# A change to a kernel

A Trainium2 kernel in raw Bass for eight cores. Each change is traced through the code before it is run; then its result is given, and at the end why.

## The inputs

From the reference program:

~~~python
D_MODEL = 1024
BATCH = 4
SEQ = 4096
DEPTH = 1
N_META = 16
CONV_WIDTH = D_MODEL
CONV_KERNEL = 31
POOL_WIDTH = D_MODEL
POOL_WINDOWS = (2, 4, 8, 16)
N_POOL_GROUPS = len(POOL_WINDOWS)
POOL_GROUP_DIM = POOL_WIDTH // N_POOL_GROUPS
N_BRANCHES = 2
D_FF = int(math.ceil(8 * D_MODEL / 3 / 256) * 256)
D_IN = 2 * CONV_WIDTH + POOL_WIDTH + N_BRANCHES * D_MODEL
RMS_EPS = 1e-6
LN_EPS = 1e-5
kernel_name = "hybrid_conv_pool_gated_encoder_block"
def setup_inputs(seed: int = 0) -> dict:
    key = jax.random.key(seed)
    ks = jax.random.split(key, 24)
    f32 = jnp.float32
    L, D = DEPTH, D_MODEL
    def nrm(k, shape, fan_in):
        return jax.random.normal(k, shape, f32) * (fan_in ** -0.5)
    def gain(k, shape):
        return 1.0 + 0.05 * jax.random.normal(k, shape, f32)
    return {
        "x": jax.random.normal(ks[0], (BATCH, SEQ, D), f32),
        "meta_tokens": jax.random.normal(ks[1], (N_META, D), f32),
        "g_mix": gain(ks[2], (L, D)),
        "w_in": nrm(ks[3], (L, D, D_IN), D),
        "b_gate": 0.02 * jax.random.normal(ks[4], (L, N_BRANCHES * D), f32),
        "w_dw": nrm(ks[5], (L, CONV_KERNEL, CONV_WIDTH), CONV_KERNEL),
        "b_dw": 0.02 * jax.random.normal(ks[6], (L, CONV_WIDTH), f32),
        "ln_g": gain(ks[7], (L, CONV_WIDTH)),
        "ln_b": 0.02 * jax.random.normal(ks[8], (L, CONV_WIDTH), f32),
        "w_conv_out": nrm(ks[9], (L, CONV_WIDTH, D), CONV_WIDTH),
        "w_pool": nrm(ks[10], (L, N_POOL_GROUPS, POOL_GROUP_DIM, POOL_GROUP_DIM), POOL_GROUP_DIM),
        "pool_scale": gain(ks[11], (L, POOL_WIDTH)),
        "w_pool_out": nrm(ks[12], (L, POOL_WIDTH, D), POOL_WIDTH),
        "w_o": nrm(ks[13], (L, D, D), D),
        "g_ffn": gain(ks[14], (L, D)),
        "w_ffn_gate": nrm(ks[15], (L, D, D_FF), D),
        "w_ffn_up": nrm(ks[16], (L, D, D_FF), D),
        "w_ffn_down": nrm(ks[17], (L, D_FF, D), D_FF),
        "g_final": gain(ks[18], (D,)),
    }
~~~

## The kernel

This version passes the check below.

~~~python
import collections
import numpy as np
import ml_dtypes
import concourse.bass as bass
import concourse.mybir as mybir
from concourse.bass_utils import run_bass_kernel_spmd
F32 = mybir.dt.float32
BF16 = mybir.dt.bfloat16
ALU = mybir.AluOpType
AF = mybir.ActivationFunctionType
D = 1024
KC = 8
SEQ = 4096
BATCH = 4
NMETA = 16
DFF = 2816
NFC = DFF // 128
NCORES = 8
TOK = 2048
TT = 512
NB = TOK // TT
HALO = 16
NPC = 5
PW = 416
EXT = NPC * PW
HE = EXT // 2
HP = PW // 2
NG = 16
KW = 31
WINS = (2, 4, 8, 16)
RMS_EPS = 1e-6
LN_EPS = 1e-5
NSLOT = 9
PIECES = ((0, 160), (160, 256), (416, 320), (736, 416), (1152, 448), (1600, 480))
NX = len(PIECES)
RW = TOK // 2 + 12
RWP = 1040
THIRDS = ((0, 684), (684, 684), (1368, 680))
S_W = 704
GRAN = 64
QSTRIDE = 1 << 22
PSUM_BASE = 1 << 21
(PC_BGA, PC_BGB, PC_PSC, PC_GMIX, PC_GFFN, PC_GFIN) = range(0, 48, 8)
PC_BDW, PC_LNG, PC_LNB = 48, 64, 80
PC_COLS = 96
class Prod:
    def __init__(self, sem):
        self.sem = sem
        self.count = 0
class Rec(Prod):
    def __init__(self, name, sem, is_pe=False):
        super().__init__(sem)
        self.name = name
        self.is_pe = is_pe
        self.ops = []
        self.waited = {}
class Sched:
    def __init__(self):
        self.bases = {}
        self.lw = {}
        self.rd = {}
        self.gcache = {}
    def gran(self, ap):
        name = ap.tensor.name
        if name not in self.bases:
            return ()
        key = (name, ap.offset, tuple(ap.ap), str(ap.dtype))
        g = self.gcache.get(key)
        if g is not None:
            return g
        base, row = self.bases[name]
        esz = mybir.dt.size(ap.dtype)
        prow, pcnt = [int(v) for v in list(ap.ap)[0]]
        p0 = (int(ap.offset) * esz) // row
        off = (int(ap.offset) * esz) % row
        pstep = max(1, prow * esz // row)
        quads = range(p0 // 32, (p0 + (pcnt - 1) * pstep) // 32 + 1)
        dims = [(int(s), int(c)) for (s, c) in list(ap.ap)[1:]] or [(1, 1)]
        ls, lc = dims[-1]
        span = ((lc - 1) * abs(ls) + 1) * esz
        offs = [off]
        for (s, c) in dims[:-1]:
            if s == 0 or c == 1:
                continue
            offs = [o + i * s * esz for o in offs for i in range(c)]
        gs = set()
        for o in offs:
            lo = (base + o) // GRAN
            hi = (base + o + span - 1) // GRAN + 1
            for q in quads:
                gs.update(range(lo + q * QSTRIDE, hi + q * QSTRIDE))
        g = frozenset(gs)
        self.gcache[key] = g
        return g
    def _deps(self, rg, wg, prod, val):
        deps = {}
        def upd(p, v):
            if deps.get(p, 0) < v:
                deps[p] = v
        lw, rd = self.lw, self.rd
        for g in rg:
            w = lw.get(g)
            if w is not None:
                upd(*w)
        for g in wg:
            w = lw.get(g)
            if w is not None:
                upd(*w)
            r = rd.get(g)
            if r:
                for p, v in r.items():
                    upd(p, v)
        for g in rg:
            r = rd.get(g)
            if r is None:
                rd[g] = {prod: val}
            else:
                r[prod] = val
        for g in wg:
            lw[g] = (prod, val)
            rd[g] = None
        return deps
    def _waits(self, rec, deps):
        for p, v in deps.items():
            if p is rec:
                if rec.is_pe:
                    continue
                assert v <= rec.count, "self-dependency on unsignaled op"
            if rec.waited.get(p, 0) >= v:
                continue
            rec.waited[p] = v
            rec.ops.append(("wait", p.sem, v))
    def _sets(self, reads, writes, xr, xw):
        rg = set(xr)
        for a in reads:
            rg.update(self.gran(a))
        wg = set(xw)
        for a in writes:
            wg.update(self.gran(a))
        return rg, wg
    def op(self, rec, fn, reads, writes, signal=True):
        rg, wg = self._sets(reads, writes, (), ())
        deps = self._deps(rg, wg, rec, rec.count + 1)
        self._waits(rec, deps)
        rec.ops.append(("ins", fn, signal))
        if signal:
            rec.count += 1
    def dma(self, rec, dsem, out_ap, in_ap, xr=(), xw=(), val=None):
        rg, wg = self._sets([in_ap], [out_ap], xr, xw)
        if val is None:
            val = dsem.count + 16
        deps = self._deps(rg, wg, dsem, val)
        if deps.get(dsem) == val:
            del deps[dsem]
        self._waits(rec, deps)
        rec.ops.append(("dma", out_ap, in_ap, dsem.sem))
        dsem.count += 16
    def wait_prod(self, rec, prod, val=None):
        val = prod.count if val is None else val
        if val > 0 and rec.waited.get(prod, 0) < val:
            rec.waited[prod] = val
            rec.ops.append(("wait", prod.sem, val))
def replay(e, rec):
    for o in rec.ops:
        if o[0] == "wait":
            e.wait_ge(o[1], o[2])
        elif o[0] == "ins":
            r = o[1](e)
            if o[2]:
                r.then_inc(rec.sem, 1)
        else:
            e.dma_start(out=o[1], in_=o[2]).then_inc(o[3], 16)
def build_nc():
    nc = bass.Bass("TRN2", target_bir_lowering=False)
    S = Sched()
    def din(name, shape, dt=F32):
        return nc.dram_tensor(name, list(shape), dt, kind="ExternalInput")
    xp_d = din("xp", [128, KC * EXT])
    xr_d = din("xr", [NB, 128, KC * TT])
    w_in = din("w_in", [40, 128, 1024])
    w_co = din("w_conv_out", [8, 128, 1024])
    w_pl = din("w_pool", [4, 128, 512])
    w_po = din("w_pool_out", [8, 128, 1024])
    w_o = din("w_o", [8, 128, 1024])
    w_fg = din("w_ffn_gate", [NFC, 128, 1024])
    w_fu = din("w_ffn_up", [NFC, 128, 1024])
    w_fd = din("w_ffn_down", [8, 128, NFC * 128])
    pc_d = din("pc", [128, PC_COLS])
    ic_d = din("invc", [128, 32])
    em_d = din("emask", [128, 32], BF16)
    wd_d = din("wdw", [128, NG * 32])
    pm_d = din("pmask", [128, 128])
    out_d = nc.dram_tensor("out", [NB, 128, KC * TT], F32, kind="ExternalOutput")
    h1_d = nc.dram_tensor("h1d", [NB, 128, KC * TT], F32, kind="Internal")
    a_d = nc.dram_tensor("ad", [KC, 128, 2, HE], BF16, kind="Internal")
    base0 = (nc.sbuf_base + 63) // 64 * 64
    top = nc.sbuf_top
    cur = [base0]
    uid = [0]
    def at(name, shape, dt, off):
        uid[0] += 1
        t = nc.alloc_sbuf_tensor_at(f"{name}", list(shape), dt, offset=off)
        row = int(np.prod(shape[1:])) * mybir.dt.size(dt)
        assert off + row <= top, (name, off + row, top)
        S.bases[t.name] = (off, row)
        return t
    def reserve(nbytes):
        off = cur[0]
        cur[0] += (nbytes + 63) // 64 * 64
        assert cur[0] <= top, (cur[0], top)
        return off
    def alloc(name, shape, dt):
        return at(name, shape, dt, reserve(int(np.prod(shape[1:])) * mybir.dt.size(dt)))
    pc = alloc("pc_s", [128, PC_COLS], F32)
    ones = alloc("ones_s", [128, 128], F32)
    invc = alloc("invc_s", [128, 32], F32)
    emask = alloc("emask_s", [128, 32], BF16)
    eps = alloc("eps_s", [128, 2], F32)
    tmp8 = alloc("tmp8", [128, 8], F32)
    oA = reserve(KC * EXT * 2)
    oB = reserve(KC * EXT * 4)
    oM = reserve(KC * TOK * 2)
    oW = reserve(16384)
    oS = reserve(NSLOT * 2048)
    NZT = 21
    oZ = reserve(NZT * 2048)
    uT = at("uT", [128, KC, 2, HE], BF16, oA)
    psb = [at(f"psb{c}", [128, EXT], F32, oB + c * EXT * 4) for c in range(KC)]
    sqx = at("sqx", [128, KC, EXT], F32, oB)
    mT = at("mT", [128, KC, 2, TOK // 2], BF16, oM)
    slot = [at(f"wslot{i}", [128, 1024], BF16, oS + i * 2048) for i in range(NSLOT)]
    slotf = [at(f"wslotf{i}", [128, 512], F32, oS + i * 2048) for i in range(NSLOT)]
    def dof(g, h):
        return oB + (g // 2) * EXT * 4 + (2 * (g % 2) + h) * 2048
    d_sb = [[at(f"d{g}_{h}", [128, TT], F32, dof(g, h)) for h in range(2)] for g in range(NG)]
    actX = [[at(f"ax{g}_{h}", [128, TT], BF16, dof(g, h)) for h in range(2)] for g in range(NG)]
    actT = [[at(f"act{c}_{b}", [128, TT], BF16, dof(2 * c + b % 2, b // 2) + 1024) for b in range(NB)]
            for c in range(KC)]
    mrg = [[at(f"mrg{c}_{b}", [128, TT], BF16, dof(2 * c + b % 2, b // 2)) for b in range(NB)]
           for c in range(KC)]
    acc_s = at("acc_s", [128, TOK // 2], F32, oW)
    acc_q = at("acc_q", [128, TOK // 2], F32, oW + 4096)
    wdw = at("wdw_s", [128, NG, 32], F32, oW + 8192)
    pmask = at("pmask_s", [128, 128], F32, oW + 10240)
    weff = at("weff", [128, KC, 1024], BF16, oW)
    xoffs = [oM, oM + 160 * 32, oM + 416 * 32, oZ, oZ + 416 * 32, oW]
    xb = [at(f"xb{i}", [128, KC, n], F32, o) for i, ((_, n), o) in enumerate(zip(PIECES, xoffs))]
    z = oZ
    rep = [at(f"rep{i}", [128, 4, RWP], BF16, z + i * 4 * RWP * 2) for i in range(2)]
    z += 2 * 4 * RWP * 2
    cw = [at(f"cw{i}", [128, 4, 4, 32], BF16, z + i * 1024) for i in range(4)]
    z += 4096
    dsq = [at(f"dsq{i}", [128, TT], F32, z + i * 2048) for i in range(2)]
    z += 4096
    sg = [at(f"sg{i}", [128, PW], F32, z + i * PW * 4) for i in range(2)]
    z += 2 * PW * 4
    aT = [at(f"aT{i}", [128, 2, HE], BF16, z + i * EXT * 2) for i in range(2)]
    z += 2 * EXT * 2
    s1 = at("s1", [128, S_W], F32, z)
    s2 = at("s2", [128, S_W], F32, z + S_W * 4)
    z += 2 * S_W * 4
    assert z <= oZ + NZT * 2048, (z - oZ, NZT * 2048)
    zt = [at(f"zt{i}", [128, TT], F32, oZ + i * 2048) for i in range(NZT)]
    h1b = [at("h1b0", [128, KC, TT], F32, oM), at("h1b1", [128, KC, TT], F32, oM + 16384),
           at("h1b2", [128, KC, TT], F32, oZ + 16384), at("h1b3", [128, KC, TT], F32, oW)]
    sq1 = [at(f"sq1_{i}", [128, TT], F32, oZ + i * 2048) for i in range(3)]
    ac1 = [at(f"ac1_{i}", [128, TT], F32, oZ + 6144 + i * 2048) for i in range(2)]
    sgf = [at(f"sgf{i}", [128, TT], F32, oZ + 10240 + i * 2048) for i in range(3)]
    vT = at("vT", [128, KC, TOK], BF16, oA)
    foff = [oM + i * 4096 for i in range(8)] + [oW + i * 4096 for i in range(4)] + \
           [oB + i * 4096 for i in range(10)]
    fT = [at(f"fT{j}", [128, TOK], BF16, foff[j]) for j in range(NFC)]
    FDB = NFC * 128 * 2
    fdoff = [oB + 40960 + i * FDB for i in range(4)] + [oZ + 16384 + i * FDB for i in range(4)]
    assert fdoff[3] + FDB <= oM and fdoff[7] + FDB <= oZ + NZT * 2048 + 2048
    wfd = [at(f"wfd{c}", [128, NFC, 128], BF16, fdoff[c]) for c in range(KC)]
    h2b = [at("h2b0", [128, KC, TT], F32, oA), at("h2b1", [128, KC, TT], F32, oA + 16384),
           at("h2b2", [128, KC, TT], F32, oS)]
    psum = []
    for i in range(8):
        t = nc.alloc_psum_tensor(f"ps{i}", [128, 512], F32)
        S.bases[t.name] = (PSUM_BASE * GRAN + i * 2048, 2048)
        psum.append(t)
    ring = [0]
    def nb():
        b = ring[0]
        ring[0] = (b + 1) % 6
        return psum[b]
    def sem(name):
        return nc.alloc_semaphore(name)
    PE = Rec("pe", sem("s_pe"), is_pe=True)
    ACT = Rec("act", sem("s_act"))
    DVE = Rec("dve", sem("s_dve"))
    POOL = Rec("pool", sem("s_pool"))
    SP = Rec("sp", sem("s_sp"))
    def dsem(name):
        return Prod(sem(name))
    cst = dsem("d_const")
    pcs = dsem("d_pc")
    wds = dsem("d_wdw")
    pms = dsem("d_pmask")
    slot_sem = [dsem(f"d_slot{i}") for i in range(NSLOT)]
    x_sem = [dsem(f"d_x{i}") for i in range(NX)]
    rep_sem = [dsem(f"d_rep{i}") for i in range(2)]
    ad_sem = [dsem(f"d_ad{i}") for i in range(2)]
    rg_sem = [dsem(f"d_rg{i}") for i in range(2 * KC)]
    h1_sem = [dsem(f"d_h1{i}") for i in range(NB)]
    sp_sem = [dsem(f"d_sp{i}") for i in range(NB)]
    fd_sem = [dsem(f"d_fd{i}") for i in range(KC)]
    h2_sem = [dsem(f"d_h2{i}") for i in range(3)]
    out_sem = dsem("d_out")
    def mm(out, lhsT, rhs, start, stop, signal=None):
        S.op(PE, lambda e: e.matmul(out, lhsT=lhsT, rhs=rhs, start=start, stop=stop),
             [lhsT, rhs], [out], signal=stop if signal is None else signal)
    def act(out, in_, func, bias=None, scale=1.0):
        kw = {}
        reads = [in_]
        if bias is not None:
            kw["bias"] = bias
            reads.append(bias)
        if not isinstance(scale, float):
            reads.append(scale)
        S.op(ACT, lambda e: e.activation(out=out, in_=in_, func=func, scale=scale, **kw), reads, [out])
    def tt(eng, out, a, b, op):
        S.op(eng, lambda e: e.tensor_tensor(out=out, in0=a, in1=b, op=op), [a, b], [out])
    def ts(eng, out, a, s, op):
        S.op(eng, lambda e: e.tensor_scalar(out=out, in0=a, scalar1=s, scalar2=None, op0=op),
             [a] + ([] if isinstance(s, float) else [s]), [out])
    def stt(eng, out, a, s, b, op0, op1):
        S.op(eng, lambda e: e.scalar_tensor_tensor(out=out, in0=a, scalar=s, in1=b, op0=op0, op1=op1),
             [a, b] + ([] if isinstance(s, float) else [s]), [out])
    def pcc(col, c):
        return pc[:, col + c:col + c + 1]
    wl = []
    for c in range(KC):
        wl.append((f"pool{c}", w_in.ap()[16 + c], False))
    for c in range(KC):
        wl.append((f"val{c}", w_in.ap()[c], False))
        wl.append((f"gate{c}", w_in.ap()[8 + c], False))
    def wl_gate(n, c):
        wl.append((f"g{n}{c}", w_in.ap()[(24 if n == "A" else 32) + c], False))
    def wl_po(n):
        wl.append((f"po{n}", w_po.ap()[n], False))
    wl_gate("A", 0)
    wl_gate("A", 1)
    wl_gate("B", 0)
    for g in range(4):
        wl.append((f"wpl{g}", w_pl.ap()[g], True))
    wl_po(0)
    wl_po(1)
    wl_gate("B", 1)
    for n in range(2, KC):
        wl_po(n)
    for c in range(2, KC):
        wl_gate("A", c)
        wl.append((f"co{c - 2}", w_co.ap()[c - 2], False))
        wl_gate("B", c)
    wl.append(("co6", w_co.ap()[6], False))
    wl.append(("co7", w_co.ap()[7], False))
    for c in range(KC):
        wl.append((f"wo{c}", w_o.ap()[c], False))
    for j in range(NFC):
        wl.append((f"fg{j}", w_fg.ap()[j], False))
        wl.append((f"fu{j}", w_fu.ap()[j], False))
    free = collections.deque(range(NSLOT))
    wnext = [0]
    whome = {}
    def load_one():
        name, src, raw = wl[wnext[0]]
        wnext[0] += 1
        s = free.popleft()
        whome[name] = s
        dst = slotf[s][:] if raw else slot[s][:]
        S.dma(POOL, slot_sem[s], dst, src)
    def prefetch():
        while free and wnext[0] < len(wl):
            load_one()
    def w(name, k=None, n0=None, n1=None):
        s = whome[name]
        if k is None:
            return slot[s][:, n0:n1]
        return slot[s][:, k * 128:(k + 1) * 128]
    def release(*names):
        for n in names:
            free.append(whome.pop(n))
        prefetch()
    bg = collections.deque()
    def pump(n):
        for _ in range(n):
            if bg:
                bg.popleft()()
    def pump_until(done, key):
        while key not in done:
            bg.popleft()()
    def x_load(p):
        o, n = PIECES[p]
        S.dma(SP if p == 0 else POOL, x_sem[p], xb[p][:].rearrange("p k t -> p (k t)"), xp_d.ap()[:, KC * o:KC * (o + n)])
    x_load(0)
    S.dma(SP, pcs, pc[:], pc_d.ap())
    for (o, i_) in ((invc[:], ic_d.ap()), (emask[:], em_d.ap())):
        S.dma(SP, cst, o, i_, val=32)
    for p in range(NX):
        if p:
            x_load(p)
        if p < 4:
            load_one()
            load_one()
    prefetch()
    S.op(DVE, lambda e: e.memset(ones[:], 1.0 / D), [], [ones[:]])
    S.op(DVE, lambda e: e.memset(eps[:, 0:1], RMS_EPS), [], [eps[:, 0:1]])
    S.op(DVE, lambda e: e.memset(eps[:, 1:2], LN_EPS), [], [eps[:, 1:2]])
    e_rms, e_ln = eps[:, 0:1], eps[:, 1:2]
    act(tmp8[:, 0:1], e_rms, AF.Ln, bias=e_rms)
    def par(ap):
        return ap.rearrange("p (e x) -> p e x", e=2)
    def alt(ap):
        return ap.rearrange("p (x e) -> p e x", e=2)
    def s1_squares(p):
        o, n = PIECES[p]
        x = xb[p]
        sq = sqx[:, :, o:o + n]
        if p < 3:
            act(sq[:, 0:4, :], x[:, 0:4, :], AF.Square)
            tt(DVE, sq[:, 4:8, :], x[:, 4:8, :], x[:, 4:8, :], ALU.mult)
            tt(DVE, sq[:, 0:4, :], sq[:, 0:4, :], sq[:, 4:8, :], ALU.add)
            tt(DVE, sq[:, 0:2, :], sq[:, 0:2, :], sq[:, 2:4, :], ALU.add)
            tt(DVE, sq[:, 0, :], sq[:, 0, :], sq[:, 1, :], ALU.add)
            return
        eng = DVE if p == 3 else POOL
        for h in range(4):
            act(sq[:, 2 * h:2 * h + 2, :], x[:, 2 * h:2 * h + 2, :], AF.Square)
        tt(eng, sq[:, 0:2, :], sq[:, 0:2, :], sq[:, 2:4, :], ALU.add)
        tt(eng, sq[:, 4:6, :], sq[:, 4:6, :], sq[:, 6:8, :], ALU.add)
        tt(eng, sq[:, 0:2, :], sq[:, 0:2, :], sq[:, 4:6, :], ALU.add)
        tt(eng, sq[:, 0, :], sq[:, 0, :], sq[:, 1, :], ALU.add)
    def s1_norm(p):
        o, n = PIECES[p]
        st = psum[6][:, 0:n]
        mm(st, ones[:], sqx[:, 0, o:o + n], True, True)
        act(st, st, AF.Ln, bias=e_rms)
        act(psum[7][:, 0:n], st, AF.Exp, scale=-0.5)
        for k in range(KC):
            stt(DVE, uT[:, k, :, o // 2:(o + n) // 2], par(xb[p][:, k, :]), pcc(PC_GMIX, k), par(psum[7][:, 0:n]),
                ALU.mult, ALU.mult)
    def pool_tile(p, c):
        o, n = PIECES[p]
        b = nb()
        for k in range(KC):
            mm(par(b[:, 0:n]), w(f"pool{c}", k), uT[:, k, :, o // 2:(o + n) // 2], k == 0, k == KC - 1)
        act(alt(psb[c][:, o:o + n]), par(b[:, 0:n]), AF.Copy)
        if p == NX - 1:
            release(f"pool{c}")
    def tiles(ps, cs):
        for c in cs:
            for p in ps:
                pool_tile(p, c)
    s1_squares(0)
    s1_norm(0)
    s1_squares(1)
    tiles((0,), (0, 1))
    s1_norm(1)
    tiles((1,), (0, 1))
    s1_squares(2)
    tiles((0, 1), (2, 3))
    s1_norm(2)
    tiles((0, 1), (4, 5))
    s1_squares(3)
    tiles((2,), range(6))
    s1_squares(4)
    s1_norm(3)
    tiles((0, 1, 2), (6, 7))
    tiles((3,), range(2))
    s1_squares(5)
    s1_norm(4)
    tiles((3,), range(2, KC))
    tiles((4,), range(1))
    s1_norm(5)
    tiles((4,), range(1, KC))
    tiles((5,), range(KC))
    S.dma(SP, wds, wdw[:].rearrange("p g n -> p (g n)"), wd_d.ap())
    S.dma(SP, pms, pmask[:], pm_d.ap())
    win_done = set()
    def windows(c):
        g = c // 2
        wd = WINS[g]
        out = []
        for ti, (t0, n) in enumerate(THIRDS):
            lo = t0 + HALO - wd // 2
            width = n + wd - 1
            step, tgl = 1, 0
            src = psb[c][:, lo:lo + width]
            while step < wd:
                nw = width - step
                dst = (s1, s2)[tgl][:, 0:nw]
                out.append(lambda dst=dst, a=src[:, 0:nw], b=src[:, step:step + nw]:
                           tt(DVE, dst, a, b, ALU.add))
                src, width = dst, nw
                step *= 2
                tgl ^= 1
            assert width == n
            def fin(src=src, t0=t0, n=n, ti=ti):
                stt(DVE, mT[:, c, :, t0 // 2:(t0 + n) // 2], alt(src), 1.0 / wd,
                    alt(psb[c][:, HALO + t0:HALO + t0 + n]), ALU.mult, ALU.subtract)
                if ti == 2:
                    tt(DVE, tmp8[:], src[:, n - 8:n], invc[:, g * 8:(g + 1) * 8], ALU.mult)
                    tt(DVE, mT[:, c, :, TOK // 2 - 4:TOK // 2], alt(tmp8[:]),
                       alt(psb[c][:, HALO + TOK - 8:HALO + TOK]), ALU.subtract)
                    win_done.add(c)
            out.append(fin)
        return out
    for c in range(KC):
        bg.extend(windows(c))
    def build_cw(g):
        o = cw[g % 4][:].rearrange("p j q (m e) -> p (j q) m e", e=2)
        i0 = emask[:].rearrange("p (m e) -> p m e", e=2).unsqueeze(1).to_broadcast([128, 16, 16, 2])
        ws = wdw[:, g, :]
        i1 = ws.rearrange("p (n e) -> p n e", e=2).unsqueeze(2).to_broadcast([128, 16, 16, 2])
        S.op(POOL, lambda e: e.tensor_tensor(out=o, in0=i0, in1=i1, op=ALU.mult), [emask[:], ws], [cw[g % 4][:]])
    def vg(c):
        for p in range(NPC):
            sl = slice(p * HP, (p + 1) * HP)
            bv, bg_ = nb(), nb()
            for k in range(KC):
                mm(par(bg_[:, 0:PW]), w(f"gate{c}", k), uT[:, k, :, sl], k == 0, k == KC - 1)
            for k in range(KC):
                mm(par(bv[:, 0:PW]), w(f"val{c}", k), uT[:, k, :, sl], k == 0, k == KC - 1)
            s_ = sg[p % 2][:]
            act(s_, bg_[:, 0:PW], AF.Sigmoid)
            tt(DVE, aT[c % 2][:, :, sl], par(bv[:, 0:PW]), par(s_), ALU.mult)
            if p == 2:
                a_out(c, 0, 3 * HP)
            pump(2)
        a_out(c, 3 * HP, HE)
        release(f"gate{c}", f"val{c}")
    def a_out(c, lo, hi):
        h = 0 if lo == 0 else 1
        S.dma(SP, ad_sem[h], a_d.ap()[c][:, :, lo:hi], aT[c % 2][:, :, lo:hi], xw=[("ad", c, h)])
    def im2col(c):
        for h in range(2):
            S.wait_prod(SP, ad_sem[h])
        for i in range(2):
            tot = rep_sem[i].count + 16 * 8
            src = a_d.ap()[c][64 * i:64 * i + 64].rearrange("(j i) e x -> i j e x", j=4)
            for s_ in range(8):
                x0 = (1 + s_) // 2
                S.dma(SP, rep_sem[i], rep[i][16 * s_:16 * s_ + 16, :, 0:RW],
                      src[:, :, (1 + s_) % 2, x0:x0 + RW], val=tot)
    def conv(c):
        pump_until(win_done, c)
        for g in (2 * c, 2 * c + 1):
            for h in range(2):
                ps = nb()
                for q in range(4):
                    for j in range(4):
                        o = ps[32 * j:32 * j + 32, :]
                        lt = cw[g % 4][:, j, q, :]
                        x0 = h * TT + 4 * q
                        r_ = rep[g % 2][:, j, x0:x0 + TT]
                        S.op(PE, lambda e, o=o, lt=lt, r_=r_, q=q, j=j: e.matmul(
                            o, lhsT=lt, rhs=r_, start=(q == 0), stop=(q == 3), tile_position=(0, 32 * j)),
                            [lt, r_], [o], signal=(q == 3 and j == 3))
                bd = pc[:, PC_BDW + g:PC_BDW + g + 1]
                act(d_sb[g][h][:], ps[:], AF.Identity, bias=bd)
                tok = slice(h * TT, (h + 1) * TT)
                dq = acc_q[:, tok] if g == 0 else dsq[h][:]
                act(dq, ps[:], AF.Square, bias=bd)
                if g == 1:
                    tt(DVE, acc_s[:, tok], d_sb[0][h][:], d_sb[1][h][:], ALU.add)
                elif g > 1:
                    tt(DVE, acc_s[:, tok], acc_s[:, tok], d_sb[g][h][:], ALU.add)
                if g > 0:
                    tt(POOL, acc_q[:, tok], acc_q[:, tok], dq, ALU.add)
                pump(1)
            if g + 4 < NG:
                build_cw(g + 4)
    for g in range(4):
        build_cw(g)
    vg(0)
    im2col(0)
    vg(1)
    for c in range(2, KC):
        vg(c)
        conv(c - 2)
        im2col(c - 1)
    zfree = collections.deque(range(NZT))
    def ztile():
        return zfree.popleft()
    def tile_mm(wname, rhs, weff_c=None):
        b = nb()
        for k in range(KC):
            lhsT = w(wname, k) if weff_c is None else weff[:, k, weff_c * 128:(weff_c + 1) * 128]
            mm(b[:], lhsT, rhs(k), k == 0, k == KC - 1)
        return b
    def u_rhs(b):
        x0 = HALO // 2 + (b // 2) * TT
        return lambda k: uT[:, k, b % 2, x0:x0 + TT]
    sA = {}
    t2 = {}
    def A(c, b):
        ps = tile_mm(f"gA{c}", u_rhs(b))
        i = sA[c, b] = ztile()
        act(zt[i][:], ps[:], AF.Sigmoid, bias=pcc(PC_BGA, c))
    def Bm(c, b):
        ps = tile_mm(f"gB{c}", u_rhs(b))
        i = t2[c, b] = ztile()
        act(zt[i][:], ps[:], AF.Sigmoid, bias=pcc(PC_BGB, c))
    def P(c, b):
        ps = tile_mm(None, lambda k: mT[:, k, b % 2, (b // 2) * TT:(b // 2 + 1) * TT], weff_c=c)
        i = t2[c, b]
        tt(DVE, zt[i][:], ps[:], zt[i][:], ALU.mult)
    ln_done = set()
    def C(c, b):
        ps = tile_mm(f"co{c}", lambda k: actT[k][b][:])
        i, j = sA.pop((c, b)), t2.pop((c, b))
        tt(DVE, zt[i][:], ps[:], zt[i][:], ALU.mult)
        tt(DVE, mrg[c][b][:], zt[i][:], zt[j][:], ALU.add)
        zfree.append(i)
        zfree.append(j)
    zfree = collections.deque(list(range(13, NZT)) + list(range(13)))
    for b in range(NB):
        A(0, b)
        pump(2)
    release("gA0")
    conv(6)
    im2col(7)
    for b in range(NB):
        A(1, b)
        pump(2)
    release("gA1")
    conv(7)
    pump(len(bg))
    lnm = {}
    def ln_stat(h):
        tok = slice(h * TT, (h + 1) * TT)
        if h == 1:
            pm, pq = psum[6], psum[7]
        else:
            pm, pq = nb(), nb()
        mm(pm[:], pmask[:], acc_s[:, tok], True, True)
        mm(pq[:], pmask[:], acc_q[:, tok], True, True)
        if h == 1:
            var, mean, rstd = acc_q[:, tok], pm[:], psum[7][:]
            ids = ()
        else:
            ids = (ztile(), ztile())
            var, mean = zt[ids[0]][:], zt[ids[1]][:]
            rstd = var
        act(var, pm[:], AF.Square)
        if h == 0:
            act(mean, pm[:], AF.Copy)
        tt(DVE, var, pq[:], var, ALU.subtract)
        lnm[h] = (var, mean, rstd, ids)
    def ln_rstd(h):
        var, _, rstd, _ = lnm[h]
        act(var, var, AF.Ln, bias=e_ln)
        act(rstd, var, AF.Exp, scale=-0.5)
    def ln_steps(h):
        _, mean, rstd, ids = lnm[h]
        out = []
        for g in range(NG):
            def step(g=g):
                d = d_sb[g][h][:]
                tt(DVE, d, d, mean, ALU.subtract)
                tt(DVE, d, d, rstd, ALU.mult)
                ln_done.add((g, h))
            out.append(step)
        last = out.pop()
        out.append(lambda: (last(), zfree.extend(ids)))
        return out
    def silu(h, c0, c1):
        for c in range(c0, c1):
            rs = rg_sem[h * KC + c]
            for g in (2 * c, 2 * c + 1):
                pump_until(ln_done, (g, h))
                act(actX[g][h][:], d_sb[g][h][:], AF.Silu, bias=pc[:, PC_LNB + g:PC_LNB + g + 1],
                    scale=pc[:, PC_LNG + g:PC_LNG + g + 1])
            for g in (2 * c, 2 * c + 1):
                r0 = 64 * (g % 2)
                for e in range(2):
                    S.dma(SP, rs, actT[c][2 * h + e][r0:r0 + 64, :], actX[g][h][e::2, :], val=64)
    def wps(g, km):
        return slot[whome[f"wpl{g}"]][:, km * 512:km * 512 + 256]
    def wps_scale(g):
        for km in range(2):
            src = slotf[whome[f"wpl{g}"]][:, km * 256:(km + 1) * 256]
            ts(POOL, wps(g, km), src, pcc(PC_PSC, 2 * g + km), ALU.mult)
    def fold(g):
        for ki in range(2):
            for h in range(2):
                ps = nb()
                for km in range(2):
                    mm(ps[:], wps(g, km)[:, ki * 128:(ki + 1) * 128],
                       w(f"po{2 * g + km}", None, h * 512, (h + 1) * 512), km == 0, km == 1)
                act(weff[:, 2 * g + ki, h * 512:(h + 1) * 512], ps[:], AF.Copy)
        release(f"wpl{g}", f"po{2 * g}", f"po{2 * g + 1}")
    for g in range(4):
        wps_scale(g)
    Bm(0, 0)
    Bm(0, 1)
    for h in range(2):
        ln_stat(h)
    Bm(0, 2)
    for h in range(2):
        ln_rstd(h)
        bg.extend(ln_steps(h))
    Bm(0, 3)
    release("gB0")
    def B1(b):
        while not zfree:
            pump(1)
        Bm(1, b)
        pump(2)
    fold(0)
    pump(2)
    B1(0)
    B1(1)
    fold(1)
    pump(2)
    B1(2)
    fold(2)
    pump(2)
    B1(3)
    release("gB1")
    fold(3)
    for b in range(NB):
        P(0, b)
        pump(1)
    silu(0, 0, 4)
    for b in range(NB):
        P(1, b)
        pump(1)
    silu(0, 4, 8)
    for b in range(3):
        A(2, b)
        pump(2)
    for c in range(2, KC):
        for b in range(NB):
            if c > 2:
                A(c, b)
            while not zfree:
                pump(1)
            Bm(c, b)
            P(c, b)
            if c == 2 and b < 2:
                silu(1, 4 * b, 4 * b + 4)
            C(c - 2, b)
            if c == 2 and b == 0:
                A(2, 3)
            pump(2)
        release(f"gA{c}", f"co{c - 2}", f"gB{c}")
    for b in range(NB):
        C(6, b)
    release("co6")
    def x_res(eng, b):
        S.dma(eng, h1_sem[b], h1b[b][:].rearrange("p k t -> p (k t)"), xr_d.ap()[b])
    x_res(POOL, 0)
    for b in range(NB):
        C(7, b)
    release("co7")
    S.wait_prod(SP, slot_sem[whome["wo7"]])
    for b in (1, 2, 3):
        x_res(SP, b)
    def sumsq(src, n, c, eng, w_=TT):
        a = ac1[n % 2][:, 0:w_]
        if c == 0:
            act(a, src, AF.Square)
        else:
            q = sq1[c % 3][:, 0:w_]
            act(q, src, AF.Square)
            tt(eng, a, a, q, ALU.add)
    def rms_stat(n, w_=TT, last=None):
        mm(psum[6][:, 0:w_], ones[:], ac1[n % 2][:, 0:w_], True, last is None)
        if last is not None:
            mm(psum[6][:, 0:w_], ones[:], last, False, True)
        t = sq1[0][:, 0:w_]
        act(t, psum[6][:, 0:w_], AF.Ln, bias=e_rms)
        act(psum[7][:, 0:w_], t, AF.Exp, scale=-0.5)
    def v_norm(b, c):
        h = h1b[b]
        stt(DVE, vT[:, c, b * TT:(b + 1) * TT], h[:, c, :], pcc(PC_GFFN, c), psum[7][:], ALU.mult, ALU.mult)
        if c < KC - 1:
            return
        S.dma(SP, sp_sem[b], h1_d.ap()[b], h[:].rearrange("p k t -> p (k t)"))
    for b in range(NB):
        for c in range(KC):
            ps = nb()
            for k in range(KC):
                mm(ps[:], w(f"wo{c}", k), mrg[k][b][:], k == 0, k == KC - 1)
            h = h1b[b][:, c, :]
            tt(DVE, h, ps[:], h, ALU.add)
            sumsq(h, b, c, POOL)
            if b == NB - 1:
                release(f"wo{c}")
            if b > 1:
                v_norm(b - 2, c)
            if c == KC - 1 and b > 0:
                rms_stat(b - 1)
    def gu(j, b):
        tok = slice(b * TT, (b + 1) * TT)
        pg, pu = nb(), nb()
        for k in range(KC):
            mm(pg[:], w(f"fg{j}", k), vT[:, k, tok], k == 0, k == KC - 1)
        for k in range(KC):
            mm(pu[:], w(f"fu{j}", k), vT[:, k, tok], k == 0, k == KC - 1)
        s_ = sgf[(j * NB + b) % 3][:]
        act(s_, pg[:], AF.Silu)
        tt(DVE, fT[j][:, tok], pu[:], s_, ALU.mult)
    for c in range(KC):
        v_norm(2, c)
    for j in range(2):
        for b in range(2):
            gu(j, b)
    rms_stat(3)
    for c in range(KC):
        v_norm(3, c)
    gu(0, 2)
    gu(1, 2)
    gu(0, 3)
    release("fg0", "fu0")
    gu(1, 3)
    release("fg1", "fu1")
    for j in range(2, NFC):
        for b in range(NB):
            gu(j, b)
        release(f"fg{j}", f"fu{j}")
        if j < 2 + KC:
            c = j - 2
            S.dma(POOL, fd_sem[c], wfd[c][:].rearrange("p j m -> p (j m)"), w_fd.ap()[c])
    def h2_load(b):
        q = b % 3
        S.wait_prod(SP, sp_sem[b])
        S.dma(SP, h2_sem[q], h2b[q][:].rearrange("p k t -> p (k t)"), h1_d.ap()[b])
    for b in range(3):
        h2_load(b)
    def out_norm(b, o, w_):
        h = h2b[b % 3]
        for c in range(KC):
            x = h[:, c, o:o + w_]
            stt(DVE, x, x, pcc(PC_GFIN, c), psum[7][:, 0:w_], ALU.mult, ALU.mult)
            if w_ < TT and c % 2:
                S.dma(SP, out_sem, out_d.ap()[b].rearrange("p (k t) -> p k t", k=KC)[:, c - 1:c + 1, o:o + w_],
                      h[:, c - 1:c + 1, o:o + w_])
        if w_ == TT:
            S.dma(SP, out_sem, out_d.ap()[b], h[:].rearrange("p k t -> p (k t)"))
    parts = [(0, 0, TT), (1, 0, TT), (2, 0, TT), (3, 0, 256), (3, 256, 256)]
    for n, (b, o, w_) in enumerate(parts):
        for c in range(KC):
            ps = nb()
            for j in range(NFC):
                mm(ps[:, 0:w_], wfd[c][:, j, :], fT[j][:, b * TT + o:b * TT + o + w_], j == 0, j == NFC - 1)
            x = h2b[b % 3][:, c, o:o + w_]
            tt(DVE, x, ps[:, 0:w_], x, ALU.add)
            if n == 4 and c == KC - 1:
                act(sq1[c % 3][:, 0:w_], x, AF.Square)
            else:
                sumsq(x, n, c, DVE, w_)
            if c == 1 and n > 0:
                pb, po, pw_ = parts[n - 1]
                rms_stat(n - 1, pw_)
                out_norm(pb, po, pw_)
                if n == 1:
                    h2_load(3)
    rms_stat(4, 256, sq1[(KC - 1) % 3][:, 0:256])
    out_norm(3, 256, 256)
    S.wait_prod(SP, out_sem)
    assert wnext[0] == len(wl) and not bg
    with nc.Block() as block:
        @block.tensor
        def _(e):
            replay(e, PE)
        @block.scalar
        def _(e):
            replay(e, ACT)
        @block.vector
        def _(e):
            replay(e, DVE)
        @block.gpsimd
        def _(e):
            replay(e, POOL)
        @block.sync
        def _(e):
            replay(e, SP)
    return nc
def _cols(wm, n):
    k = wm.shape[0] // 128
    return np.ascontiguousarray(wm.reshape(k, 128, n, 128).transpose(2, 1, 0, 3)).reshape(n, 128, k * 128)
def _host_inputs(inputs):
    f32 = np.float32
    x = np.asarray(inputs["x"], f32)
    meta = np.asarray(inputs["meta_tokens"], f32)
    def arr(name):
        return np.asarray(inputs[name], f32)[0]
    def fm(v):
        return np.asarray(v, f32).reshape(KC, 128).T
    pc = np.zeros((128, PC_COLS), f32)
    bg = arr("b_gate")
    for col, v in ((PC_BGA, bg[:D]), (PC_BGB, bg[D:]), (PC_PSC, arr("pool_scale")), (PC_GMIX, arr("g_mix")),
                   (PC_GFFN, arr("g_ffn")), (PC_GFIN, np.asarray(inputs["g_final"], f32))):
        pc[:, col:col + 8] = fm(v)
    for col, v in ((PC_BDW, arr("b_dw")), (PC_LNG, arr("ln_g")), (PC_LNB, arr("ln_b"))):
        pc[:, col:col + NG] = np.repeat(v.reshape(NG, 64), 2, 1).T
    zero = np.zeros((1, D), f32)
    wdw = arr("w_dw")
    taps = np.stack([np.concatenate([wdw, zero], 0), np.concatenate([zero, wdw], 0)], 0)
    wdw_t = taps.reshape(2, 4, 8, NG, 4, 16).transpose(2, 5, 3, 4, 1, 0).reshape(128, NG * 32)
    emask = np.zeros((128, 32), ml_dtypes.bfloat16)
    emask[np.arange(128)[:, None], 2 * (np.arange(128) % 16)[:, None] + np.arange(2)[None, :]] = 1
    pmask = np.zeros((128, 128), f32)
    pmask[0::2, 0::2] = 1.0 / D
    pmask[1::2, 1::2] = 1.0 / D
    T = SEQ + NMETA
    w_pool = arr("w_pool")
    shared = {
        "w_in": _cols(arr("w_in"), 40),
        "w_conv_out": _cols(arr("w_conv_out"), 8),
        "w_pool": np.ascontiguousarray(
            w_pool.transpose(0, 2, 1).reshape(4, 2, 128, 256).transpose(0, 2, 1, 3)).reshape(4, 128, 512),
        "w_pool_out": np.ascontiguousarray(arr("w_pool_out")).reshape(8, 128, 1024),
        "w_o": _cols(arr("w_o"), 8),
        "w_ffn_gate": _cols(arr("w_ffn_gate"), NFC),
        "w_ffn_up": _cols(arr("w_ffn_up"), NFC),
        "w_ffn_down": _cols(arr("w_ffn_down"), 8),
        "pc": pc, "emask": emask, "pmask": pmask, "wdw": np.ascontiguousarray(wdw_t),
    }
    maps = []
    for core in range(NCORES):
        b, half = core // 2, core % 2
        xe = np.zeros((EXT, D), f32)
        if half == 0:
            xe[0:HALO] = meta[NMETA - HALO:NMETA]
            xe[HALO:] = x[b, 0:EXT - HALO]
        else:
            xe[0:HALO + TOK] = x[b, TOK - HALO:SEQ]
        invc = np.zeros((128, 32), f32)
        for g, w in enumerate(WINS):
            left = w // 2
            right = w - 1 - left
            for jj in range(8):
                if half == 0:
                    cnt = w
                else:
                    t = T - 8 + jj
                    cnt = min(t + right + 1, T) - max(t - left, 0)
                invc[:, g * 8 + jj] = 1.0 / cnt
        m = dict(shared)
        m["xp"] = np.concatenate(
            [xe[o:o + n].reshape(n // 2, 2, KC, 128).transpose(3, 2, 1, 0).reshape(128, KC * n) for o, n in PIECES], 1)
        m["xr"] = np.ascontiguousarray(
            xe[HALO:HALO + TOK].reshape(2, TT, 2, KC, 128).transpose(0, 2, 4, 3, 1)).reshape(NB, 128, KC * TT)
        m["invc"] = invc
        maps.append(m)
    return maps
def _gather(results, core):
    o = np.asarray(results[core]["out"]).reshape(2, 2, 128, KC, TT)
    return o.transpose(0, 4, 1, 3, 2).reshape(TOK, D)
_NC_CACHE = {}
def kernel(**inputs):
    maps = _host_inputs(inputs)
    if "nc" not in _NC_CACHE:
        _NC_CACHE["nc"] = build_nc()
    nc = _NC_CACHE["nc"]
    res = run_bass_kernel_spmd(nc, maps, core_ids=list(range(NCORES)))
    out = np.empty((BATCH, SEQ, D), np.float32)
    for core in range(NCORES):
        b, half = core // 2, core % 2
        out[b, half * TOK:(half + 1) * TOK] = _gather(res.results, core)
    return out
~~~

## The check

Each version is built for the chip and then run in the instruction-level simulator with its race detector on. The run must end, and the outputs must be finite and agree with the reference within bounds. A version can fail by a data race, a semaphore race, a deadlock, NaN or inf, wrong values, a read of memory that it has not written, or a refusal by the build. The simulator fills memory that was never written with NaN and refuses most reads of bytes that still belong to an earlier tile.

## Change 1, to the kernel above

~~~diff
--- before.py
+++ after.py
@@ -19,7 +19,7 @@
 TOK = 2048
 TT = 512
 NB = TOK // TT
-HALO = 16
+HALO = 15
 NPC = 5
 PW = 416
 EXT = NPC * PW
@@ -35,9 +35,9 @@
 NX = len(PIECES)
 RW = TOK // 2 + 12
 RWP = 1040
-THIRDS = ((0, 684), (684, 684), (1368, 680))
-S_W = 704
-GRAN = 64
+THIRDS = ((0, 672), (672, 672), (1344, 704))
+S_W = 720
+GRAN = 32
 QSTRIDE = 1 << 22
 PSUM_BASE = 1 << 21
 (PC_BGA, PC_BGB, PC_PSC, PC_GMIX, PC_GFFN, PC_GFIN) = range(0, 48, 8)
@@ -540,11 +540,10 @@
             S.wait_prod(SP, ad_sem[h])
         for i in range(2):
             tot = rep_sem[i].count + 16 * 8
-            src = a_d.ap()[c][64 * i:64 * i + 64].rearrange("(j i) e x -> i j e x", j=4)
-            for s_ in range(8):
-                x0 = (1 + s_) // 2
-                S.dma(SP, rep_sem[i], rep[i][16 * s_:16 * s_ + 16, :, 0:RW],
-                      src[:, :, (1 + s_) % 2, x0:x0 + RW], val=tot)
+            for j in range(4):
+                for r in range(2):
+                    src = bass.AP(a_d, (128 * c + 64 * i + 16 * j) * EXT + HE * r, [[EXT, 16], [1, 4], [1, RW]])
+                    S.dma(SP, rep_sem[i], rep[i][r::2, j, 0:RW], src, val=tot)
     def conv(c):
         pump_until(win_done, c)
         for g in (2 * c, 2 * c + 1):
@@ -592,8 +591,8 @@
             mm(b[:], lhsT, rhs(k), k == 0, k == KC - 1)
         return b
     def u_rhs(b):
-        x0 = HALO // 2 + (b // 2) * TT
-        return lambda k: uT[:, k, b % 2, x0:x0 + TT]
+        x0 = (HALO + b % 2) // 2 + (b // 2) * TT
+        return lambda k: uT[:, k, 1 - b % 2, x0:x0 + TT]
     sA = {}
     t2 = {}
     def A(c, b):
@@ -632,22 +631,15 @@
     lnm = {}
     def ln_stat(h):
         tok = slice(h * TT, (h + 1) * TT)
-        if h == 1:
-            pm, pq = psum[6], psum[7]
-        else:
-            pm, pq = nb(), nb()
+        pm, pq = (psum[6], psum[7]) if h else (nb(), nb())
         mm(pm[:], pmask[:], acc_s[:, tok], True, True)
         mm(pq[:], pmask[:], acc_q[:, tok], True, True)
-        if h == 1:
-            var, mean, rstd = acc_q[:, tok], pm[:], psum[7][:]
-            ids = ()
-        else:
-            ids = (ztile(), ztile())
-            var, mean = zt[ids[0]][:], zt[ids[1]][:]
-            rstd = var
+        ids = (ztile(),) if h else (ztile(), ztile())
+        mean = zt[ids[0]][:]
+        var = acc_q[:, tok] if h else zt[ids[1]][:]
+        rstd = psum[7][:] if h else var
         act(var, pm[:], AF.Square)
-        if h == 0:
-            act(mean, pm[:], AF.Copy)
+        act(mean, pm[:], AF.Copy)
         tt(DVE, var, pq[:], var, ALU.subtract)
         lnm[h] = (var, mean, rstd, ids)
     def ln_rstd(h):
@@ -660,7 +652,10 @@
         for g in range(NG):
             def step(g=g):
                 d = d_sb[g][h][:]
-                tt(DVE, d, d, mean, ALU.subtract)
+                if h == 0:
+                    tt(DVE, d, d, mean, ALU.subtract)
+                    d1, m1 = d_sb[g][1][:], lnm[1][1]
+                    tt(POOL, d1, d1, m1, ALU.subtract)
                 tt(DVE, d, d, rstd, ALU.mult)
                 ln_done.add((g, h))
             out.append(step)
@@ -902,9 +897,9 @@
     zero = np.zeros((1, D), f32)
     wdw = arr("w_dw")
     taps = np.stack([np.concatenate([wdw, zero], 0), np.concatenate([zero, wdw], 0)], 0)
-    wdw_t = taps.reshape(2, 4, 8, NG, 4, 16).transpose(2, 5, 3, 4, 1, 0).reshape(128, NG * 32)
+    wdw_t = taps.reshape(2, 4, 8, NG, 4, 16).transpose(5, 2, 3, 4, 1, 0).reshape(128, NG * 32)
     emask = np.zeros((128, 32), ml_dtypes.bfloat16)
-    emask[np.arange(128)[:, None], 2 * (np.arange(128) % 16)[:, None] + np.arange(2)[None, :]] = 1
+    emask[np.arange(128)[:, None], 2 * (np.arange(128) // 8)[:, None] + np.arange(2)[None, :]] = 1
     pmask = np.zeros((128, 128), f32)
     pmask[0::2, 0::2] = 1.0 / D
     pmask[1::2, 1::2] = 1.0 / D
~~~

### Trace

1. Hunks in order.
- `HALO` 16→15: shifts `psb`, `uT` and the host `xe`.
- `THIRDS`, `S_W = 720`: widths of `s1`, `s2`. `GRAN = 32`: every wait that `Sched` derives.
- `im2col`: eight DMAs per `i` into `rep[i][r::2, j, 0:RW]` from a hand-built `a_d` pattern, on `rep_sem[i]`.
- `u_rhs`: plane and offset in `uT`.
- `ln_stat`: one more `zt` tile, ScalarE copy out of `psum[6]`.
- `ln_steps`: the h=1 subtraction moves to `POOL`.
- Host: partition order of `wdw_t` and `emask`.

2. Halo. Token t sits at extended index t+15. For even tokens 2m+15 = 2(m+7)+1, so plane 1 and x0=7; the code gives `1 - 0` and `15 // 2 = 7`. For odd tokens 2(m+8) means plane 0 and x0=8, which matches. b=3 reads 520:1032 of 1040. The odd bf16 offset is element-aligned, which is the rule in the Trainium skill "SBUF — State Buffer". Indices agree.

3. Windows. With wd=16 and t0=1344: lo=1351, width=719, end 2070 ≤ 2080; the first `dst` is 718 ≤ 720 wide. The Z sum is 16640+4096+4096+3328+8320+5760 = 42240 ≤ 43008. The assert holds, and the 84 background steps are unchanged.

4. `im2col` values. Destination partition is r+2(4·ci+sh) = 8·ci+s with s = 2·sh+r. The source is plane r at sh+x, extended index 2x+s, token 2x+s−15. The old form gave 2x+1+s−16, the same token. The last source index is 3+1035 = 1038 < 1040, written by `a_out`. `transpose(5, 2, ...)` puts weights on ci·8+s and `emask` uses `p // 8`. The channel is 128c+64i+16j+ci as before. How `dma_start` pairs a [64,1036] destination with a [16,4,1036] source is not printed.

5. `im2col` ordering. There are still 8 DMAs, so `tot` is 128, 256, … 1024. The r=0 DMA of each j waits on the PE readers and the old `tot`; r=1 follows on SP behind those waits and writes the other partitions. Both `ad_sem` waits remain at the top. Nothing is lost here.

6. LayerNorm tiles. After `A(0,·)` and `A(1,·)` tiles 0..12 are free. `Bm` takes 0, 1; `ln_stat` takes 2, 3, 4; `Bm` takes 5, 6; `B1` takes 7..10. Does the unguarded `A(2, 0..2)` run dry? Pumps reach 14 after `B1(3)` and 18 after `P(0,·)`, so step 16 has returned 2 and 3. Four tiles serve three `A` calls and `Bm(2,0)`; `C(0,0)` frees two before `A(2, 3)`. The deque never empties at a pop.

7. `POOL` subtraction. `d1` and `m1 = zt[4]` are SBUF, legal for GpSimd. `act(mean, pm[:], AF.Copy)` writes `zt[4]` before any step runs, and `tt` lists it as a read, so POOL waits on ACT. The h=1 multiply waits on POOL through `lw`. `psum[6]` now has ScalarE as its only reader; `psum[7]` goes DVE read, ACT write, DVE read, each tracked.

8. `GRAN` on PSUM. Every PSUM boundary in use (320, 512, 640, 832, 896, 960, 1024 bytes) is a multiple of 64, so those waits are the same as before.

9. `GRAN` on `aT`. `aT[0]` starts at oZ+28160 and `aT[1]` at +32320, both 64-aligned. `a_out(c, 0, 3 * HP)` reads bytes 0..1248 of each plane. 1248 = 19.5·64 = 39·32. With 64-byte granules the p=3 write `tt(DVE, aT[c % 2][:, :, sl], ...)` shared granule 19 with the DMA just issued, so DVE waited `ad_sem[0]` ≥ 16(c+1) inside `vg(c)`. With 32-byte granules that wait disappears.

10. What did that wait order? The program runs `vg(0)`, `im2col(0)`, `vg(1)`, `vg(2)`, `conv(0)`, `im2col(1)`, `vg(3)`.
- `a_out(0,h)` takes `ad_sem[h]` to 16, and `im2col(0)` waits for it.
- `a_out(1,0)` is booked at 32 and `a_out(2,0)` at 48. No `wait_prod` lies between them, and the keys `("ad", c, h)` differ. SP waits only on DVE counts.
- In `vg(2)` DVE waits `ad_sem[0]` ≥ 16 only.
- In `vg(3)`, p=0 overwrites `aT[1]`, whose reader is (`ad_sem[0]`, 32), so DVE waits ≥ 32.

Does DVE already know 48 there? Only SP waits for 48, in `im2col(1)`. The first consumer of those DMAs is `conv(1)`, after `vg(3)`; `conv(0)` depends on `rep_sem` = 128 from `im2col(0)`. No chain reaches DVE. The Trainium skill "DMA: Bandwidth & Descriptors" states that each engine posts its own +1, and that with two DMAs in flight on one semaphore the later one's early completions can fill the count. The wait ≥ 32 can therefore be met by a mix of increments from `a_out(1,0)` and `a_out(2,0)`.

11. The old code shows the same 32/48 pattern on `ad_sem[1]`, which needs resolving. There DVE waited `ad_sem[0]` ≥ 48 at `vg(2)` p=3, before `a_out(2,1)` could issue. The same skill page says an engine's semaphore write lands only after that engine's earlier writes. `a_out(1,1)` and `a_out(2,0)` both span 128 partitions on all 16 engines from SP, in that order, so the full 48 implied that `a_out(1,1)` had landed. That closure rested on the wait removed in step 9. Now `vg(3)` p=3 also waits `ad_sem[1]` ≥ 32 with two DMAs unordered.

12. Later trips. `a_out(3,h)` issues after `im2col(1)` has waited 48, so the wait ≥ 48 in `vg(4)` is unambiguous; `vg(7)` waits 96 with 112 issued behind SP's wait for 96. Only trip c=3 is exposed. `slot_sem` has one DMA per slot at a time, ordered through `lw`, whatever the granule size.

13. Weighing. Values, bounds, space, tile counts and operand rules close in steps 2 to 8. The open fault is the wait `ad_sem[0]` ≥ 32 in `vg(3)`, which is present in the recorded program on every schedule and comes before any LayerNorm code. The overwrite of `aT[1]` while it is still read is its consequence and ranks second. A refusal of the new `im2col` shapes rests on unseen builder lines and is not counted. A detector that takes one queue's DMAs as whole and in order would let the run through. The forecast is a semaphore race on `ad_sem`.

Verdict before the run: it fails with a semaphore race (chance of passing: 40 in 100).

### Result

The version failed with a semaphore race.

~~~text
SemaphoreRace: DVE (I-7751) waits for semaphore $126 d_ad0 >= 32, which can be met by SP (I-9616) (incremented it to 32) and also by SP (I-9620) (incremented it to 48): on hardware the wait may pass after either.
~~~

## Trying a fix

Step 10 found this fault: the DVE wait `d_ad0 >= 32` is the overwrite of `aT[1]` in `vg(3)`, and SP's 32 and 48 are `a_out(1,0)` and `a_out(2,0)`. `GRAN = 32` removed the ordering wait; step 11's `ad_sem[1]` needs the same cure.

~~~diff
--- before.py
+++ after.py
@@ -535,4 +535,5 @@
     def a_out(c, lo, hi):
         h = 0 if lo == 0 else 1
+        S.wait_prod(SP, ad_sem[h])
         S.dma(SP, ad_sem[h], a_d.ap()[c][:, :, lo:hi], aT[c % 2][:, :, lo:hi], xw=[("ad", c, h)])
     def im2col(c):
~~~

SP now waits for each half's earlier count before issuing the next store, so 48 is ordered after all increments behind 32, on both semaphores. The wait names only stores already issued, so no cycle forms; counts, space and `GRAN` stay. The `im2col` tails in step 5 keep their PE waits. The remaining risk is a hidden fault in the hand-built `im2col` source, whose index arithmetic agrees, or in the LayerNorm move. Chance of passing: 86 in 100.

The patched version passed the check.

The pass confirms that the counts are ordered; on a chip the patched version was not run. It cures the fault: SP waits for the earlier store's full count before the next one on that half issues. Only c = 2 gains waits, one per half, since `im2col` had already made SP wait for the others. What is given up is the overlap of `a_out(2,h)` with `a_out(1,h)`. No run tested the LayerNorm or `im2col` hunks alone.

## Why change 1 failed

For a wait for at least a count that the waiting engine does not already know to be reached, on a semaphore raised by equal DMA increments as here, an increment it does not count is safe only if ordered after the wait or after the increments counted. Before the change, DVE's wait at p=3 of `vg(1)` supplied that order. The Trainium skill "DMA: Bandwidth & Descriptors" says engines post +1 separately: eight finishing both stores lift 16 to 32 while eight may still read `aT[1]`. A chip is therefore exposed too, subject to timing (not run).

The trace in hindsight. Steps 9 and 10 decide the case, and both hold. Step 8's list leaves out the ends at 1280, 1664, 1792 and 1920 bytes, which are multiples of 64 too.

The message settles step 13's doubt: the detector does not accept DVE's wait for 32 with two unordered DMAs of one queue on this semaphore. Step 4 left the pairing of the `dma_start` shapes open; the patched version keeps those shapes, so they build and give right values in the simulator only. Step 11's account of why the old `ad_sem[1]` pattern passed is an inference from the strongly ordered semaphore write, not run; the patched version does not depend on it.

To carry over. When the granule of an address-based dependency tracker shrinks, list the waits that came only from accesses sharing a granule. Then, for each wait on a DMA semaphore, check that every increment which it does not count is still ordered after that wait or after the increments which it counts. Waiting for the earlier DMA's full count before the next DMA on that semaphore issues is one way to get that order.
